# A change to a kernel

A Trainium2 kernel in Tile for eight cores. Each change is traced through the code before it is run; then its result is given, and at the end why.

## The inputs

From the reference program:

~~~python
D_MODEL = 1024
BATCH = 1
SEQ = 1024
DEPTH = 2
HEAD_DIM = 64
N_A_LAYERS = DEPTH // 2
N_B_LAYERS = DEPTH - N_A_LAYERS
MEM_LEN = 256
MEM_HEADS = 4
MEM_W = MEM_HEADS * HEAD_DIM
CONV_W = D_MODEL - MEM_W
CONV_K = 31
NSA_HEADS = (D_MODEL - MEM_W) // HEAD_DIM
NSA_W = NSA_HEADS * HEAD_DIM
NSA_KV_GROUPS = 2
HEADS_PER_GROUP = NSA_HEADS // NSA_KV_GROUPS
CMP_L = 32
CMP_STRIDE = 16
CMP_HID = 256
SEL_L = 64
N_SEL = 16
WIN = 512
Q_BLOCK = 128
D_FF = 4 * D_MODEL
KV_W = 6 * NSA_KV_GROUPS * HEAD_DIM
A_IN_W = 2 * CONV_W + MEM_W
B_IN_W = NSA_W + MEM_W + 3 * NSA_HEADS
kernel_name = 'yoco_conformer_nsa_hybrid'
~~~

The reference program's inputs, by name, type and shape, before any split over the cores:

~~~text
x: bfloat16 [1, 1024, 1024]
mem: bfloat16 [1, 256, 1024]
norm_mix_g: bfloat16 [2, 1024]
norm_mlp_g: bfloat16 [2, 1024]
mem_norm_g: bfloat16 [1024]
w_mem_kv: bfloat16 [2, 1024, 512]
mem_q_norm_g: bfloat16 [2, 64]
mem_k_norm_g: bfloat16 [2, 64]
w_out: bfloat16 [2, 1024, 1024]
w_mlp_in: bfloat16 [2, 1024, 4096]
w_mlp_out: bfloat16 [2, 4096, 1024]
a_w_in: bfloat16 [1, 1024, 1792]
a_b_glu: bfloat16 [1, 1536]
a_dw: bfloat16 [1, 31, 768]
a_dw_b: bfloat16 [1, 768]
a_ln_g: bfloat16 [1, 768]
a_ln_b: bfloat16 [1, 768]
b_w_in: bfloat16 [1, 1024, 1060]
b_gate_b: bfloat16 [1, 36]
b_q_norm_g: bfloat16 [1, 64]
kv_norm_g: bfloat16 [1024]
w_kv: bfloat16 [1024, 768]
k_norm_g: bfloat16 [3, 64]
cmp_pe_k: bfloat16 [32, 64]
cmp_pe_v: bfloat16 [32, 64]
cmp_w1_k: bfloat16 [2048, 256]
cmp_w2_k: bfloat16 [256, 64]
cmp_w1_v: bfloat16 [2048, 256]
cmp_w2_v: bfloat16 [256, 64]
~~~

## The kernel

This version passes the check below. Parts that the changes do not touch are left out, as marked.

~~~python
import numpy as np
import ml_dtypes
from concourse import mybir
import concourse.bass as bass
F32 = mybir.dt.float32
BF = mybir.dt.bfloat16
F16 = mybir.dt.float16
I32 = mybir.dt.int32
AF = mybir.ActivationFunctionType
ALU = mybir.AluOpType
AX = mybir.AxisListType
ALL = [list(range(8))]
NEG = -1.0e30
PAD = -60000.0
def input_shard_spec():
    return {}
def _tables():
    bf = ml_dtypes.bfloat16
    q = np.arange(128)
    causal = np.where(q[None, :] <= q[:, None], 0.0, NEG)
    far = np.where(q[None, :] > q[:, None], 0.0, NEG)
    n = np.arange(64)
# ... lines 23 to 36 left out
    flags[0, :, 0] = 0.0
    return static_bf, static_h, percore.astype(bf), flags
def kernel(tc, ins, outs):
    nc = tc.nc
    V, S, G, T = nc.vector, nc.scalar, nc.gpsimd, nc.tensor
# ... lines 42 to 48 left out
    with es:
        cp = es.enter_context(tc.sbuf_pool(name="cp", bufs=1))
        wk = es.enter_context(tc.sbuf_pool(name="wk", bufs=1))
        pp = es.enter_context(tc.psum_pool(name="pp", bufs=1))
        def big(shape=(128, 2, 512), dt=F32, name="pbig"):
            return pp.tile(list(shape), dt, tag="big", bufs=2, name=name)
        def small(shape=(128, 512), dt=F32, name="psm"):
            return pp.tile(list(shape), dt, tag="sm", bufs=3, name=name)
        def outp(shape=(128, 6, 65), dt=F32, name="po"):
            return pp.tile(list(shape), dt, tag="po", bufs=1, name=name)
        def slot(shape, dt, name):
            return cp.tile(list(shape), dt, tag="r8", bufs=7, name=name)
        def ring(shape, name):
            return cp.tile(list(shape), BF, tag="ring", bufs=7, name=name)
        pid = nc.sync.partition_id()
        x = ins["x"]
        dma = nc.sync.dma_start
        xm = cp.tile([128, 1024], BF, tag="xm", name="xm")
        dma(out=xm[:], in_=x[0, bass.ds(pid * 128, 128), :])
        xh = cp.tile([32, 1024], BF, tag="mixT", name="xh")
        dma(out=xh[:], in_=x[0, bass.ds((pid * 128 + 992) % 1024, 32), :])
        gb = {}
        def load_g(name, ap):
            t = cp.tile([128, 1024], BF, tag="gb", bufs=2, name="g_" + name)
            dma(out=t[:], in_=ap.partition_broadcast(128))
            gb[name] = t
        load_g("mix0", ins["norm_mix_g"][0, :])
        hb = cp.tile([128, 384], F16, name="hb")
        dma(out=hb[:], in_=d_h[:, :])
        id16, ones16, par16 = hb[:, 0:128], hb[:, 128:256], hb[:, 256:384]
        cb = cp.tile([128, 128 * 6], BF, name="cb")
        dma(out=cb[:], in_=d_bf[:, :])
        idb = cb[:, 0:128]
        causT, farT = cb[:, 128:256], cb[:, 256:384]
        caus, far = cb[:, 384:512], cb[:, 512:640]
        onesb = cb[:, 640:768]
        dw_rows = wk.tile([31, 768], BF, tag="q16", name="dw_rows")
        dma(out=dw_rows[:], in_=ins["a_dw"][0, :, :])
        pv_rows = cp.tile([30, 128], BF, name="pv_rows")
        dma(out=pv_rows[0:12, :], in_=ins["a_b_glu"][0, :].rearrange("(r c) -> r c", c=128))
        dma(out=pv_rows[12:18, :], in_=ins["a_dw_b"][0, :].rearrange("(r c) -> r c", c=128))
        dma(out=pv_rows[18:24, :], in_=ins["a_ln_g"][0, :].rearrange("(r c) -> r c", c=128))
        dma(out=pv_rows[24:30, :], in_=ins["a_ln_b"][0, :].rearrange("(r c) -> r c", c=128))
        fl = cp.tile([128, 8], F32, name="fl")
        dma(out=fl[:], in_=d_fl[bass.ds(pid, 1), :, :].rearrange("o p f -> (o p) f"))
        dwb = wk.tile([1, 768], BF, tag="ctmp", bufs=1, name="dwb")
        dma(out=dwb[:], in_=ins["a_dw_b"][0:1, :])
        a_w = ins["a_w_in"][0, :, :].rearrange("(k p) n -> p k n", p=128)
        awq = cp.tile([128, 8, 256], BF, tag="r4", bufs=3, name="awq")
        dma(out=awq[:], in_=a_w[:, :, 1536:1792])
        aw = []
        for i in range(3):
            w = slot([128, 8, 2, 256], BF, f"aw{i}")
            for b in range(2):
                dma(out=w[:, :, b, :], in_=a_w[:, :, b * 768 + i * 256 : b * 768 + (i + 1) * 256])
            aw.append(w)
        memx = cp.tile([128, 2, 1024], BF, tag="r4", bufs=3, name="memx")
        dma(out=memx[:], in_=ins["mem"][0, :, :].rearrange("(a p) d -> p a d", p=128))
        load_g("mem", ins["mem_norm_g"][:])
        gh = cp.tile([128, 9, 64], BF, name="gh")
        for i, ap in enumerate(
            [
                ins["mem_q_norm_g"][0, :],
# ... lines 112 to 119 left out
        ):
            dma(out=gh[:, i, :], in_=ap.partition_broadcast(128))
        wmk = []
        for l in range(2):
            w = slot([128, 8, 512], BF, f"wmk{l}")
            dma(out=w[:], in_=ins["w_mem_kv"][l, :, :].rearrange("(k p) n -> p k n", p=128))
            wmk.append(w)
        load_g("mlp0", ins["norm_mlp_g"][0, :])
        def load_wout(l):
            v = ins["w_out"][l, :, :].rearrange("(k p) n -> p k n", p=128)
            us = []
            for i in range(2):
                w = ring([128, 4, 1024], f"wo{l}_{i}")
                dma(out=w[:], in_=v[:, 4 * i : 4 * i + 4, :])
                us.append(w)
            return us
        def load_mlp(l):
            vi = ins["w_mlp_in"][l, :, :].rearrange("(k p) n -> p k n", p=128)
            vo = ins["w_mlp_out"][l, :, :].rearrange("(f p) n -> p f n", p=128)
            wi, wo = [], []
            for i in range(8):
                w = ring([128, 8, 512], f"wi{l}_{i}")
                dma(out=w[:], in_=vi[:, :, i * 512 : (i + 1) * 512])
                wi.append(w)
            for i in range(8):
                w = ring([128, 16, 256], f"wp{l}_{i}")
                dma(out=w[:], in_=vo[:, (i % 2) * 16 : (i % 2 + 1) * 16, (i // 2) * 256 : (i // 2 + 1) * 256])
                wo.append(w)
            return wi, wo
        mhalf = cp.tile([128, 1], F32, name="mhalf")
        V.memset(mhalf[:], -0.5)
        def rsqrt(dst, src, eps):
            p, n = src.shape
            ve = wk.tile([128, 16], F32, tag="ve", bufs=2, name="ve")
            V.tensor_scalar(out=ve[0:p, 0:n], in0=src, scalar1=eps, scalar2=None, op0=ALU.add)
            G.tensor_tensor(out=dst, in0=ve[0:p, 0:n], in1=mhalf[0:p, :].to_broadcast([p, n]), op=ALU.pow)
        def rms_rows(src, n, tag):
            p = src.shape[0]
            jk = wk.tile([128, 1024], BF, tag="junk", bufs=2, name="jk")
            ss = wk.tile([128, 1], F32, tag="ss", bufs=4, name="ss")
            S.activation(jk[0:p, 0:n], src, AF.Square, scale=float(n) ** -0.5, accum_out=ss[0:p, :])
            rs = wk.tile([128, 1], F32, tag="rs", bufs=6, name="rs")
            rsqrt(rs[0:p, :], ss[0:p, :], 1e-6)
            return rs
        def norm16(src, rs, g):
            p = src.shape[0]
            h = wk.tile([128, 1024], F16, tag="h16", bufs=2, name="h16")
            V.scalar_tensor_tensor(out=h[0:p, :], in0=src, scalar=rs[0:p, :], in1=g[0:p, :], op0=ALU.mult, op1=ALU.mult)
            return h
        def norm_split(src, rs, g):
            h32 = cp.tile([128, 1024], F32, tag="xres", bufs=2, name="h32")
            V.scalar_tensor_tensor(out=h32[:], in0=src, scalar=rs[:, :], in1=g[:, :], op0=ALU.mult, op1=ALU.mult)
            hi = wk.tile([128, 1024], F16, tag="h16", bufs=2, name="hi")
            S.copy(hi[:], h32[:])
            lo = wk.tile([128, 1024], F16, tag="junk", bufs=2, name="lo")
            V.tensor_tensor(out=lo[:], in0=h32[:], in1=hi[:], op=ALU.subtract)
            return hi, lo
        def headnorm(src3, nh, gap, out3, out_lo=None):
            sq = wk.tile([128, 8, 64], F32, tag="hsq", bufs=1, name="hsq")
            S.activation(sq[:, 0:nh, :], src3, AF.Square, scale=0.125)
            ss = wk.tile([128, 16], F32, tag="hss", bufs=2, name="hss")
            V.tensor_reduce(out=ss[:, 0:nh], in_=sq[:, 0:nh, :], axis=AX.X, op=ALU.add)
            rs = wk.tile([128, 16], F32, tag="hrs", bufs=2, name="hrs")
            rsqrt(rs[:, 0:nh], ss[:, 0:nh], 1e-6)
            tmp = wk.tile([128, 8, 64], F32, tag="htmp", bufs=1, name="htmp")
            V.tensor_tensor(
                out=tmp[:, 0:nh, :], in0=src3, in1=rs[:, 0:nh].unsqueeze(2).to_broadcast([128, nh, 64]), op=ALU.mult
            )
            gbc = gap.unsqueeze(1).to_broadcast([128, nh, 64])
            if out_lo is None:
                V.tensor_tensor(out=out3, in0=tmp[:, 0:nh, :], in1=gbc, op=ALU.mult)
            else:
                V.tensor_tensor(out=tmp[:, 0:nh, :], in0=tmp[:, 0:nh, :], in1=gbc, op=ALU.mult)
                V.tensor_copy(out3, tmp[:, 0:nh, :])
                V.tensor_tensor(out=out_lo, in0=tmp[:, 0:nh, :], in1=out3, op=ALU.subtract)
        rs_m = rms_rows(xm[:], 1024, "m")
        h_m, h_ml = norm_split(xm[:], rs_m, gb["mix0"])
        rs_h = rms_rows(xh[:], 1024, "h")
        h_h = norm16(xh[:], rs_h, gb["mix0"])
        hT = cp.tile([128, 8, 160], F16, tag="hTt", bufs=2, name="hT")
        hTl = cp.tile([128, 8, 128], F16, tag="hTt", bufs=2, name="hTl")
        def transpose8(h, p, evac):
            pt = small([128, 8, 128], F16, "ptr")
            for k in range(8):
                T.transpose(pt[:, k, 0:p], h[0:p, k * 128 : (k + 1) * 128], id16[0:p, 0:p])
            evac(pt)
        def ev_main(pt):
            V.tensor_copy(hT[:, 0:4, 32:160], pt[:, 0:4, :])
            S.copy(hT[:, 4:8, 32:160], pt[:, 4:8, :])
        transpose8(h_m, 128, ev_main)
        transpose8(h_ml, 128, lambda pt: S.copy(hTl[:], pt[:]))
        transpose8(h_h, 32, lambda pt: V.tensor_copy(hT[:, :, 0:32], pt[:, :, 0:32]))
        pvt = small([128, 256], BF, "pvt")
        T.transpose(pvt[:, 0:30], pv_rows[:, :], idb[0:30, 0:30])
        pv = cp.tile([128, 30], F32, name="pv")
        V.tensor_copy(pv[:], pvt[:, 0:30])
        dwt = small([128, 6, 32], BF, "dwt")
        for j in range(6):
            T.transpose(dwt[:, j, 0:31], dw_rows[:, j * 128 : (j + 1) * 128], idb[0:31, 0:31])
        dwT = cp.tile([128, 6, 31], F32, name="dwT")
        V.tensor_scalar(out=dwT[:], in0=dwt[:, :, 0:31], scalar1=0.5, scalar2=None, op0=ALU.mult)
        bgh = cp.tile([128, 6], F32, name="bgh")
        V.tensor_scalar(out=bgh[:], in0=pv[:, 6:12], scalar1=0.5, scalar2=None, op0=ALU.mult)
        lnp = cp.tile([128, 12], F32, name="lnp")
        V.tensor_scalar(out=lnp[:], in0=pv[:, 18:30], scalar1=0.5, scalar2=None, op0=ALU.mult)
        V.tensor_scalar(out=gh[:, 0:3, :], in0=gh[:, 0:3, :], scalar1=0.125, scalar2=None, op0=ALU.mult)
        dgs = []
        for j in range(6):
            dg = ring([128, 31, 128], f"dg{j}")
            for k in range(31):
                if j % 3 == 2:
                    S.activation(dg[:, k, :], idb, AF.Copy, scale=dwT[:, j, k : k + 1])
                else:
                    V.tensor_scalar(out=dg[:, k, :], in0=idb, scalar1=dwT[:, j, k : k + 1], scalar2=None, op0=ALU.mult)
            dgs.append(dg)
        wo0 = load_wout(0)
        pq = small([128, 256], F32, "pq")
        for k in range(8):
            T.matmul(pq[:], hT[:, k, 32:160], awq[:, k, :], start=(k == 0), stop=False)
            T.matmul(pq[:], hTl[:, k, :], awq[:, k, :], start=False, stop=(k == 7))
        qm0 = wk.tile([128, 4, 2, 64], F16, tag="qm0", name="qm0")
        headnorm(pq[:].rearrange("p (h d) -> p h d", h=4), 4, gh[:, 0, :], qm0[:, :, 0, :], qm0[:, :, 1, :])
        vT = cp.tile([128, 6, 160], F16, tag="v2", name="vT")
        pcv = big((128, 2, 512), F32, "pcv")
        pcf = pcv[:].rearrange("p a b -> p (a b)")
        for b, (c0, c1) in enumerate(((0, 512), (512, 768))):
            T.matmul(pcf[:, c0:c1], onesb[0:1, :], dwb[:, c0:c1], start=True, stop=False, skip_group_check=True)
        for j in range(6):
            ub = small([128, 2, 160], F32, "ub")
            for b in range(2):
                for k in range(8):
                    T.matmul(ub[:, b, :], aw[j // 2][:, k, b, (j % 2) * 128 : (j % 2 + 1) * 128], hT[:, k, :], start=(b == 0 and k == 0), stop=(k == 7), skip_group_check=True)
            th = wk.tile([128, 160], F32, tag="th", bufs=2, name="th")
            S.activation(th[:], ub[:, 1, :], AF.Tanh, bias=bgh[:, j : j + 1], scale=0.5)
            ua = wk.tile([128, 160], F32, tag="ua", bufs=2, name="ua")
            S.activation(ua[:], ub[:, 0, :], AF.Identity, bias=pv[:, j : j + 1])
            V.scalar_tensor_tensor(out=vT[:, j, :], in0=th[:], scalar=1.0, in1=ua[:], op0=ALU.add, op1=ALU.mult)
            G.tensor_scalar(out=vT[:, j, 0:32], in0=vT[:, j, 0:32], scalar1=fl[:, 0:1], scalar2=None, op0=ALU.mult)
            for k in range(31):
                T.matmul(pcf[:, j * 128 : (j + 1) * 128], vT[:, j, 2 + k : 130 + k], dgs[j][:, k, :], start=False, stop=(k == 30 and j in (3, 5)), skip_group_check=True)
        bst = wk.tile([128, 3, 6], F32, tag="bst", name="bst")
        for i in range(3):
            V.bn_stats(out=bst[:, i, :], in_=pcf[:, i * 256 : (i + 1) * 256])
        mv_ = wk.tile([128, 2], F32, tag="mv", name="mv_")
        V.bn_aggr(out=mv_[:], in_=bst[:].rearrange("p a b -> p (a b)"))
        rl = wk.tile([128, 1], F32, tag="rl", name="rl")
        rsqrt(rl[:], mv_[:, 1:2], 1e-5)
        nb = wk.tile([128, 1], F32, tag="nb", name="nb")
        V.scalar_tensor_tensor(out=nb[:], in0=mv_[:, 0:1], scalar=-1.0, in1=rl[:], op0=ALU.mult, op1=ALU.mult)
        yn = wk.tile([128, 768], F16, tag="h16", bufs=2, name="yn")
        V.tensor_scalar(out=yn[:, 0:384], in0=pcf[:, 0:384], scalar1=mv_[:, 0:1], scalar2=rl[:], op0=ALU.subtract, op1=ALU.mult)
        S.activation(yn[:, 384:768], pcf[:, 384:768], AF.Identity, bias=nb[:], scale=rl[:])
        pyt = small([128, 6, 128], F16, "pyt")
        for j in range(6):
            T.transpose(pyt[:, j, :], yn[:, j * 128 : (j + 1) * 128], id16)
        yy = wk.tile([128, 6, 128], F16, tag="yy", bufs=1, name="yy")
        ty = wk.tile([128, 6, 128], F16, tag="ty", bufs=1, name="ty")
        mixT = cp.tile([128, 8, 128], F16, tag="mixT", name="mixT0")
        for j in range(6):
            S.activation(ty[:, j, :], pyt[:, j, :], AF.Tanh, bias=lnp[:, 6 + j : 7 + j], scale=lnp[:, j : j + 1])
            V.tensor_scalar(out=yy[:, j, :], in0=pyt[:, j, :], scalar1=lnp[:, j : j + 1], scalar2=lnp[:, 6 + j : 7 + j], op0=ALU.mult, op1=ALU.add)
            if j % 3 == 2:
                V.scalar_tensor_tensor(out=mixT[:, j - 2 : j + 1, :], in0=ty[:, j - 2 : j + 1, :], scalar=1.0, in1=yy[:, j - 2 : j + 1, :], op0=ALU.add, op1=ALU.mult)
        memT = cp.tile([128, 8, 256], F16, tag="r4", bufs=3, name="memT")
        memTl = cp.tile([128, 8, 256], F16, tag="r4", bufs=3, name="memTl")
        for a in range(2):
            rs_a = rms_rows(memx[:, a, :], 1024, "mem")
            h_a, h_al = norm_split(memx[:, a, :], rs_a, gb["mem"])
            def ev_mem(pt, dst, a=a):
                V.tensor_copy(dst[:, 0:4, a * 128 : (a + 1) * 128], pt[:, 0:4, :])
                S.copy(dst[:, 4:8, a * 128 : (a + 1) * 128], pt[:, 4:8, :])
# ... lines 291 to 293 left out
        def mem_kv(l):
            split = l == 0
            if split:
                kd = cp.tile([128, 4, 256], F16, tag="km0", name="kd")
            km = cp.tile([66, 4, 256], F16, tag="km", name=f"km{l}")
            G.memset(km[64:66, :, :], 0.0)
            G.memset(km[64:65, :, :], 1.0)
            vm = cp.tile([128, 2, 4, 65], F16, tag="vm", name=f"vm{l}")
            G.memset(vm[:, :, :, 64:65], 1.0)
            for a in range(2):
                asl = slice(a * 128, (a + 1) * 128)
                pm = small([128, 512], F32, "pm")
                for k in range(8):
                    T.matmul(pm[:], memT[:, k, asl], wmk[l][:, k, :], start=(k == 0), stop=(k == 7 and not split), skip_group_check=True)
                if split:
                    for k in range(8):
                        T.matmul(pm[:, 0:256], memTl[:, k, asl], wmk[l][:, k, 0:256], start=False, stop=(k == 7), skip_group_check=True)
                S.copy(vm[:, a, :, 0:64], pm[:, 256:512].rearrange("p (h d) -> p h d", h=4))
                src = pm[:, 0:256].rearrange("p (h d) -> p h d", h=4)
                if split:
                    kn = wk.tile([128, 4, 3, 64], F16, tag="kn0", bufs=1, name="kn0")
# ... lines 315 to 323 left out
                else:
                    kn = wk.tile([128, 4, 64], F16, tag="kn", bufs=1, name="kn")
# ... lines 326 to 333 left out
        def q_transposed(q16, nh, name):
            qt = cp.tile([66, nh, 128], F16, tag=name, name=name)
            V.memset(qt[64:66, 0:nh, :], 1.0)
            V.memset(qt[64:65, 0:nh, :], 0.0)
            for c0 in range(0, nh, 8):
                n = min(8, nh - c0)
                pt = small([128, 8, 128], F16, "pqt")
                for h in range(n):
                    T.transpose(pt[0:64, h, :], q16[:, c0 + h, :], id16)
                V.tensor_copy(qt[0:64, c0 : c0 + n, :], pt[0:64, 0:n, :])
            return qt
        def with_max(qt, h0, nh, m):
            qa = wk.tile([66, 6, 128], F16, tag="qa", bufs=2, name="qa")
            G.tensor_copy(qa[:, 0:nh, :], qt[:, h0 : h0 + nh, :])
            nm = wk.tile([128, 6], F16, tag="nm", bufs=3, name="nm")
            V.tensor_scalar(out=nm[:, 0:nh], in0=m[:, 0:nh], scalar1=PAD, scalar2=-1.0, op0=ALU.max, op1=ALU.mult)
            per = (nh + 1) // 2
            for b in range(2):
                pr = small([128, 512], F32, "pr")
                for i in range(per):
                    T.matmul(pr[64:65, i * 128 : (i + 1) * 128], nm[:, b * per + i : b * per + i + 1], id16, start=True, stop=True)
                S.copy(qa[64:65, b * per : (b + 1) * per, :].rearrange("p h q -> p (h q)"), pr[64:65, 0 : per * 128])
            return qa, per
        def weighted(nh, qa, per, tiles, k_of, v_of, mask_of, np_=128):
            po = outp()
            for kt in range(tiles):
# ... lines 360 to 366 left out
                pt = wk.tile([128, 2, 384], F16, tag="pt", bufs=3, name="pt")
# ... lines 368 to 378 left out
        def recip_sum(po, nh):
            rc = wk.tile([128, 6], F32, tag="rc", bufs=3, name="rc")
            V.tensor_scalar(out=rc[:, 0:nh], in0=po[:, 0:nh, 64], scalar1=1e-30, scalar2=None, op0=ALU.max)
            V.reciprocal(out=rc[:, 0:nh], in_=rc[:, 0:nh])
            return rc
        def mem_attention(l, qts, out3):
            pairs = list(zip(Kmem[l], qts))
            pm = big((128, 4, 256), F32, "pms")
            for h in range(4):
                for i, (kt_, q) in enumerate(pairs):
                    n = 128 if i + 1 < len(pairs) else 65
                    T.matmul(pm[:, h, :], q[0:n, h, :], kt_[0:n, h, :], start=(i == 0), stop=(i + 1 == len(pairs)))
            m = wk.tile([128, 6], F32, tag="m6", bufs=3, name="m6")
            V.tensor_reduce(out=m[:, 0:4], in_=pm[:], axis=AX.X, op=ALU.max)
            qa, per = with_max(qts[-1], 0, 4, m)
            pairs[-1] = (Kmem[l][-1], qa)
            po = outp()
            for kt in range(2):
                st = big((128, 2, 512), F32, "st")
                for h in range(4):
                    for i, (kt_, q) in enumerate(pairs):
                        n = 128 if i + 1 < len(pairs) else 65
                        T.matmul(st[:, h // 2, (h % 2) * 128 : (h % 2 + 1) * 128], kt_[0:n, h, kt * 128 : (kt + 1) * 128], q[0:n, h, :], start=(i == 0), stop=(i + 1 == len(pairs)))
                pt = wk.tile([128, 2, 384], F16, tag="pt", bufs=3, name="pt")
                S.activation(pt[:, :, 0:256], st[:, :, 0:256], AF.Exp)
                for h in range(4):
                    T.matmul(po[:, h, :], pt[:, h // 2, (h % 2) * 128 : (h % 2 + 1) * 128], Vmem[l][:, kt, h, :], start=(kt == 0 and h == 0), stop=(kt == 1), skip_group_check=True)
            rc = recip_sum(po, 4)
            V.tensor_tensor(out=out3, in0=po[:, 0:4, 0:64], in1=rc[:, 0:4].unsqueeze(2).to_broadcast([128, 4, 64]), op=ALU.mult)
        pqt = small([128, 4, 128], F16, "pqt0")
        for h in range(4):
            T.transpose(pqt[:, h, :], qm0[:, h, :, :].rearrange("p a d -> p (a d)"), id16)
        qt0 = cp.tile([128, 4, 128], F16, name="qt0")
        V.tensor_copy(qt0[:], pqt[:])
        qth = cp.tile([66, 4, 128], F16, tag="qtm", name="qth")
        V.memset(qth[64:66, :, :], 0.0)
        S.copy(qth[0:64, :, :], pqt[0:64, :, :])
        mo = wk.tile([128, 4, 64], F16, tag="mo", bufs=2, name="mo")
        mem_attention(0, (qt0, qth), mo[:])
        ptm = small([128, 8, 128], F16, "ptm")
        for i in range(2):
            T.transpose(ptm[:, i, :], mo[:, 2 * i : 2 * i + 2, :].rearrange("p h d -> p (h d)"), id16)
        V.tensor_copy(mixT[:, 6:8, :], ptm[:, 0:2, :])
        def out_proj(mixT, wo, xin, name):
            px = big((128, 2, 512), F32, "px")
            for b in range(2):
                for k in range(8):
                    T.matmul(px[:, b, :], mixT[:, k, :], wo[k // 4][:, k % 4, b * 512 : (b + 1) * 512], start=(k == 0), stop=(k == 7))
            xo = cp.tile([128, 1024], F32, tag="xres", bufs=2, name=name)
            V.tensor_tensor(out=xo[:], in0=px[:].rearrange("p a b -> p (a b)"), in1=xin, op=ALU.add)
            return xo
        x1 = out_proj(mixT, wo0, xm[:], "x1")
        def mlp(l, xin, g, wi, wo, finish):
            rs = rms_rows(xin, 1024, "mlp")
            h = norm16(xin, rs, g)
            hm = cp.tile([128, 8, 128], F16, tag="hTt", bufs=2, name="hm")
            transpose8(h, 128, ev_to(hm))
            hid = slot([128, 32, 128], F16, f"hid{l}")
            for u in range(8):
                ph = small([128, 4, 128], F32, "ph")
                for f in range(4):
                    for k in range(8):
                        T.matmul(ph[:, f, :], wi[u][:, k, f * 128 : (f + 1) * 128], hm[:, k, :], start=(k == 0), stop=(k == 7))
                r_ = wk.tile([128, 4, 128], F16, tag="relu", bufs=2, name="relu")
                S.activation(r_[:], ph[:], AF.Relu)
                V.tensor_tensor(out=hid[:, 4 * u : 4 * u + 4, :], in0=r_[:], in1=r_[:], op=ALU.mult)
            for c in range(4):
                px = small([128, 256], F32, "pmo")
                for f in range(32):
                    T.matmul(px[:], hid[:, f, :], wo[2 * c + f // 16][:, f % 16, :], start=(f == 0), stop=(f == 31))
                finish(c, px)
        def ev_to(dst):
            def f(pt):
                V.tensor_copy(dst[:, 0:4, :], pt[:, 0:4, :])
                S.copy(dst[:, 4:8, :], pt[:, 4:8, :])
            return f
        mlp0 = load_mlp(0)
        x2 = cp.tile([128, 1024], F32, tag="xres", bufs=2, name="x2")
        def fin0(c, px):
            cs = slice(c * 256, (c + 1) * 256)
            V.tensor_tensor(out=x2[:, cs], in0=px[:], in1=x1[:, cs], op=ALU.add)
        load_g("kv", ins["kv_norm_g"][:])
        load_g("mix1", ins["norm_mix_g"][1, :])
        kvv = ins["w_kv"][:, :].rearrange("(k p) n -> p k n", p=128)
        bwv = ins["b_w_in"][0, :, :].rearrange("(k p) n -> p k n", p=128)
        wkvA = slot([128, 8, 512], BF, "wkvA")
        wkvB = cp.tile([128, 8, 256], BF, tag="r4", bufs=3, name="wkvB")
        wbs = [slot([128, 8, 512], BF, f"wb{i}") for i in range(2)]
        wbg = cp.tile([128, 8, 36], BF, name="wbg")
        dma(out=wkvA[:], in_=kvv[:, :, 256:768])
        dma(out=wkvB[:], in_=kvv[:, :, 0:256])
        for i in range(2):
            dma(out=wbs[i][:], in_=bwv[:, :, i * 512 : (i + 1) * 512])
        dma(out=wbg[:], in_=bwv[:, :, 1024:1060])
        gateb = cp.tile([128, 36], BF, name="gateb")
        dma(out=gateb[:], in_=ins["b_gate_b"][0, :].partition_broadcast(128))
        pc_t = cp.tile([128, 192], BF, name="pc_t")
        dma(out=pc_t[:], in_=d_pc[bass.ds(pid, 1), :, :].rearrange("o p f -> (o p) f"))
        mlp(0, x1[:], gb["mlp0"], mlp0[0], mlp0[1], fin0)
        w1, w2 = [], []
        for nm_ in ("k", "v"):
            w = slot([128, 16, 256], BF, "w1" + nm_)
            dma(out=w[:], in_=ins["cmp_w1_" + nm_][:, :].rearrange("(k p) n -> p k n", p=128))
            w1.append(w)
            w = cp.tile([128, 2, 64], BF, name="w2" + nm_)
            dma(out=w[:], in_=ins["cmp_w2_" + nm_][:, :].rearrange("(k p) n -> p k n", p=128))
            w2.append(w)
        pe_rows = cp.tile([16, 2, 128], BF, name="pe_rows")
        for i, nm_ in enumerate(("k", "v")):
            dma(out=pe_rows[:, i, :], in_=ins["cmp_pe_" + nm_][:, :].rearrange("(a b) d -> a (b d)", b=2))
        load_g("mlp1", ins["norm_mlp_g"][1, :])
        rs_x = rms_rows(x2[:], 1024, "x2")
        h_kv = norm16(x2[:], rs_x, gb["kv"])
        hkT = cp.tile([128, 8, 128], F16, tag="hTt", bufs=2, name="hkT")
        transpose8(h_kv, 128, ev_to(hkT))
        pkv = big((128, 2, 512), F32, "pkv")
        for b, (c0, c1) in enumerate(((256, 768), (0, 256))):
            for k in range(8):
                T.matmul(pkv[:, b, 0 : c1 - c0], hkT[:, k, :], (wkvA, wkvB)[b][:, k, :], start=(k == 0), stop=(k == 7))
        kk = wk.tile([128, 4, 64], F16, tag="kk", name="kk")
        headnorm(pkv[:, 0, 0:128].rearrange("p (h d) -> p h d", h=2), 2, gh[:, 6, :], kk[:, 0:2, :])
        headnorm(pkv[:, 0, 256:384].rearrange("p (h d) -> p h d", h=2), 2, gh[:, 7, :], kk[:, 2:4, :])
        vsend = wk.tile([128, 256], F16, tag="vsend", bufs=3, name="vsend")
        S.copy(vsend[:, 0:128], pkv[:, 0, 128:256])
        S.copy(vsend[:, 128:256], pkv[:, 0, 384:512])
        csend0 = wk.tile([128, 256], F16, tag="vsend", bufs=3, name="csend0")
# ... lines 505 to 508 left out
        ksend = wk.tile([64, 4, 128], F16, tag="ksend", name="ksend")
        V.tensor_copy(ksend[:], pk[0:64, :, :])
        pcs = small([128, 4, 64], F32, "pcs")
        for i in range(4):
            for p in range(2):
                T.matmul(pcs[64 * p : 64 * p + 64, i, :], csend0[:, i * 64 : (i + 1) * 64], par16[:, p * 64 : (p + 1) * 64], start=True, stop=True)
        csend = wk.tile([128, 4, 64], F16, tag="vsend", bufs=3, name="csend")
        V.tensor_copy(csend[:], pcs[:])
        Kgs = []
        for i in range(2):
            Kg = slot([66, 15, 256], F16, "Kg")
            G.memset(Kg[0:64, 0:7, :], 0.0)
            G.memset(Kg[64:66, 0:7, :], PAD)
            G.memset(Kg[64:66, 7:15, :], 0.0)
            G.memset(Kg[64:65, :, :], 1.0)
            Kgs.append(Kg)
        Vg = slot([128, 15, 256], F16, "Vg")
        G.memset(Vg[:, 0:7, :], 0.0)
        Cg = cp.tile([128, 8, 256], F16, tag="r4", bufs=3, name="Cg")
        def allgather(dst, src, pat="R p f -> S p R f", sizes=None):
            with tc.collective(replica_groups=ALL, shared_outs=[dst], sems=1) as cc:
                (r,) = cc.sems
                inc = cc.remote_dma_broadcast_einops(dst, src, remote_sem=r, repeat=pat, sizes=sizes)
                cc.wait_inc(r, inc, acquire=[dst])
        for i in range(2):
            allgather(Kgs[i][0:64, 7:15, :], ksend[:, 2 * i : 2 * i + 2, :].rearrange("p i t -> p (i t)"))
        allgather(Vg[:, 7:15, :], vsend[:])
        allgather(Cg[:], csend[:].rearrange("p i t -> p (i t)"))
        h_q = norm16(x2[:], rs_x, gb["mix1"])
        hqT = cp.tile([128, 8, 128], F16, tag="hTt", bufs=2, name="hqT")
        transpose8(h_q, 128, ev_to(hqT))
        pu = big((128, 2, 512), F32, "pu")
        for b in range(2):
            for k in range(8):
                T.matmul(pu[:, b, :], hqT[:, k, :], wbs[b][:, k, :], start=(k == 0), stop=(k == 7))
        pg = small([128, 36], F32, "pg")
        for k in range(8):
            T.matmul(pg[:], hqT[:, k, :], wbg[:, k, :], start=(k == 0), stop=(k == 7))
        gates = cp.tile([128, 12, 3], F32, name="gates")
        gf = gates[:].rearrange("p h b -> p (h b)")
        V.tensor_tensor(out=gf, in0=pg[:], in1=gateb[:], op=ALU.add)
        S.activation(gf, gf, AF.Tanh, scale=0.5)
        V.tensor_scalar(out=gf, in0=gf, scalar1=1.0, scalar2=0.5, op0=ALU.add, op1=ALU.mult)
        u3 = pu[:].rearrange("p a (h d) -> p (a h) d", d=64)
        q16 = wk.tile([128, 12, 64], F16, tag="q16", name="q16")
        for c0 in (0, 6):
            headnorm(u3[:, c0 : c0 + 6, :], 6, gh[:, 2, :], q16[:, c0 : c0 + 6, :])
        qm1 = wk.tile([128, 4, 64], F16, tag="mo", bufs=2, name="qm1")
        headnorm(u3[:, 12:16, :], 4, gh[:, 1, :], qm1[:])
# ... lines 558 to 560 left out
        mix1 = cp.tile([128, 1024], F16, tag="xm", name="mix1")
        mem_attention(1, (qtm1,), mix1[:, 768:1024].rearrange("p (h d) -> p h d", h=4))
        dv = V.partition_id()
        dg_ = G.partition_id()
        Ka = slot([66, 4, 1024], F16, "Ka")
        for i in range(4):
            V.tensor_copy(Ka[:, i, :].rearrange("p (r t) -> p r t", t=128), Kgs[i // 2][:, bass.ds(dv, 8), (i % 2) * 128 : (i % 2 + 1) * 128])
        Vs = cp.tile([128, 8, 2, 65], F16, tag="v2", name="Vs")
        Vw = cp.tile([128, 5, 2, 65], F16, name="Vw")
# ... lines 570 to 574 left out
        acc = cp.tile([128, 12, 64], F32, tag="c3", name="acc")
        def combine(po, g, br, first):
            rc = recip_sum(po, 6)
            V.tensor_tensor(out=rc[:, 0:6], in0=rc[:, 0:6], in1=gates[:, g * 6 : g * 6 + 6, br], op=ALU.mult)
            dst = acc[:, g * 6 : g * 6 + 6, :]
            bc = rc[:, 0:6].unsqueeze(2).to_broadcast([128, 6, 64])
            if first:
                V.tensor_tensor(out=dst, in0=po[:, :, 0:64], in1=bc, op=ALU.mult)
            else:
                tmp = wk.tile([128, 6, 64], F32, tag="ctmp", bufs=1, name="ctmp")
                V.tensor_tensor(out=tmp[:], in0=po[:, :, 0:64], in1=bc, op=ALU.mult)
                G.tensor_tensor(out=dst, in0=dst, in1=tmp[:], op=ALU.add)
        def branch(br, g, nk, koff, kidx, mask, v_of, mask_of, first):
            m2 = wk.tile([128, 6, 2], F32, tag="m12", bufs=3, name="m2")
            half = nk // 2
            for h in range(6):
                for i in range(2):
                    o = i * half
                    pf = small([128, 512], F32, "ps1")
                    ms_ = [(c - o, mk) for c, mk in mask if o <= c < o + half]
                    T.matmul(pf[:, 0:half], qt1[:, g * 6 + h, :], Ka[:, kidx, koff + o : koff + o + half], start=True, stop=not ms_, skip_group_check=True)
# ... lines 596 to 598 left out
            m = wk.tile([128, 6], F32, tag="m6", bufs=3, name="m6")
# ... lines 600 to 610 left out
        peT = cp.tile([128, 2, 16], BF, name="peT")
# ... lines 612 to 617 left out
        hb_c = cp.tile([128, 4], F32, name="hb_c")
        V.tensor_copy(hb_c[:], pb[:, :, 0])
        C2 = cp.tile([128, 4, 520], F16, tag="r4", bufs=3, name="C2")
# ... lines 621 to 634 left out
        uu = wk.tile([128, 4, 128], F32, tag="hsq", bufs=1, name="uu")
        for i in range(4):
            V.tensor_scalar(out=uu[:, i, :], in0=phid[:, i, :], scalar1=hb_c[:, i : i + 1], scalar2=None, op0=ALU.add)
        u2 = wk.tile([128, 4, 128], F32, tag="htmp", bufs=1, name="u2")
        G.tensor_tensor(out=u2[:], in0=uu[:], in1=uu[:], op=ALU.mult)
        G.tensor_scalar(out=u2[:], in0=u2[:], scalar1=0.044715, scalar2=1.0, op0=ALU.mult, op1=ALU.add)
        G.tensor_tensor(out=u2[:], in0=u2[:], in1=uu[:], op=ALU.mult)
        S.activation(u2[:], u2[:], AF.Tanh, scale=0.7978845608028654)
        ge = wk.tile([128, 4, 128], F16, tag="relu", bufs=2, name="ge")
        V.scalar_tensor_tensor(out=ge[:], in0=u2[:], scalar=1.0, in1=uu[:], op0=ALU.add, op1=ALU.mult)
# ... lines 645 to 650 left out
        kc_raw = wk.tile([128, 1, 64], F32, tag="kc_raw", name="kc_raw")
        V.tensor_scalar(out=kc_raw[:, 0, :], in0=pkc[:, 0, :], scalar1=0.5, scalar2=None, op0=ALU.mult)
        kc16 = wk.tile([128, 1, 64], F16, tag="kc16", name="kc16")
        headnorm(kc_raw[:], 1, gh[:, 5, :], kc16[:])
        Vc = cp.tile([64, 2, 65], F16, name="Vc")
        G.memset(Vc[:, :, 64:65], 1.0)
        V.tensor_scalar(out=Vc[:, :, 0:64], in0=pkc[0:64, 1:3, :], scalar1=0.5, scalar2=None, op0=ALU.mult)
        pkt = small([128, 128], F16, "pkt")
        T.transpose(pkt[0:64, :], kc16[:, 0, :], id16)
        Kc = cp.tile([66, 2, 64], F16, name="Kc")
        V.memset(Kc[64:66, :, :], 0.0)
        V.memset(Kc[64:65, :, :], 1.0)
        V.tensor_copy(Kc[0:64, :, :], pkt[0:64, :].rearrange("p (g n) -> p g n", g=2))
        for g in range(2):
            ps = small([128, 6, 64], F32, "psc")
            T.matmul(ps[:], idb, pc_t[:, 0:64].unsqueeze(1).to_broadcast([128, 6, 64]), start=True, stop=False, skip_group_check=True)
            for h in range(6):
                T.matmul(ps[:, h, :], qt1[:, g * 6 + h, :], Kc[:, g, :], start=False, stop=(h == 5), skip_group_check=True)
            m = wk.tile([128, 6], F32, tag="m6", bufs=3, name="m6")
            V.tensor_reduce(out=m[:], in_=ps[:], axis=AX.X, op=ALU.max)
            qa, per = with_max(qt1, g * 6, 6, m)
            po = weighted(6, qa, per, 1, lambda kt, b, g=g: Kc[:, g, :], lambda kt, h, g=g: Vc[:, g, :], lambda kt: pc_t[0:64, 64:192], 64)
            combine(po, g, 0, False)
        V.tensor_copy(mix1[:, 0:768], acc[:].rearrange("p h d -> p (h d)"))
        mixT1 = cp.tile([128, 8, 128], F16, tag="mixT", name="mixT1")
        transpose8(mix1, 128, ev_to(mixT1))
        wo1 = load_wout(1)
        mlp1 = load_mlp(1)
        x3 = out_proj(mixT1, wo1, x2[:], "x3")
        out_v = outs[0][0, :, :].rearrange("(r t) d -> t r d", r=8)
        def fin1(c, px):
            cs = slice(c * 256, (c + 1) * 256)
            ob = wk.tile([128, 256], BF, tag="vsend", bufs=3, name="ob")
            V.tensor_tensor(out=ob[:], in0=px[:], in1=x3[:, cs], op=ALU.add)
            fin = cp.tile([128, 8, 256], BF, tag="r4", bufs=3, name="fin")
            allgather(fin[:], ob[:])
            dma(out=out_v[:, :, cs], in_=fin[:])
        mlp(1, x3[:], gb["mlp1"], mlp1[0], mlp1[1], fin1)
~~~

## The check

Each version is built for the chip and then run in the instruction-level simulator with its race detector on. The run must end, and the outputs must be finite and agree with the reference within bounds. A version can fail by a data race, a semaphore race, a deadlock, NaN or inf, wrong values, a read of memory that it has not written, or a refusal by the build. The simulator fills memory that was never written with NaN and refuses most reads of bytes that still belong to an earlier tile. Tile gives a tile its slot at its first write; tiles of one tag take their slots in the order in which the code first writes them, while other ready work may be reordered; a deadlock over slots is found when the kernel is built.

## Change 1, to the kernel above

~~~diff
--- before.py
+++ after.py
@@ -57,9 +57,9 @@
         def outp(shape=(128, 6, 65), dt=F32, name="po"):
             return pp.tile(list(shape), dt, tag="po", bufs=1, name=name)
         def slot(shape, dt, name):
-            return cp.tile(list(shape), dt, tag="r8", bufs=7, name=name)
+            return cp.tile(list(shape), dt, tag="r8", bufs=13, name=name)
         def ring(shape, name):
-            return cp.tile(list(shape), BF, tag="ring", bufs=7, name=name)
+            return slot(shape, BF, name)
         pid = nc.sync.partition_id()
         x = ins["x"]
         dma = nc.sync.dma_start
@@ -96,12 +96,6 @@
         a_w = ins["a_w_in"][0, :, :].rearrange("(k p) n -> p k n", p=128)
         awq = cp.tile([128, 8, 256], BF, tag="r4", bufs=3, name="awq")
         dma(out=awq[:], in_=a_w[:, :, 1536:1792])
-        aw = []
-        for i in range(3):
-            w = slot([128, 8, 2, 256], BF, f"aw{i}")
-            for b in range(2):
-                dma(out=w[:, :, b, :], in_=a_w[:, :, b * 768 + i * 256 : b * 768 + (i + 1) * 256])
-            aw.append(w)
         memx = cp.tile([128, 2, 1024], BF, tag="r4", bufs=3, name="memx")
         dma(out=memx[:], in_=ins["mem"][0, :, :].rearrange("(a p) d -> p a d", p=128))
         load_g("mem", ins["mem_norm_g"][:])
@@ -120,16 +114,28 @@
         ):
             dma(out=gh[:, i, :], in_=ap.partition_broadcast(128))
         wmk = []
-        for l in range(2):
+        def load_wmk(l):
             w = slot([128, 8, 512], BF, f"wmk{l}")
             dma(out=w[:], in_=ins["w_mem_kv"][l, :, :].rearrange("(k p) n -> p k n", p=128))
             wmk.append(w)
+        load_wmk(0)
+        aw = []
+        for i in range(3):
+            w = slot([128, 8, 2, 256], BF, f"aw{i}")
+            for b in range(2):
+                dma(out=w[:, :, b, :], in_=a_w[:, :, b * 768 + i * 256 : b * 768 + (i + 1) * 256])
+            aw.append(w)
         load_g("mlp0", ins["norm_mlp_g"][0, :])
+        gate = [None]
+        def touch(w):
+            if gate[0] is not None:
+                G.tensor_copy(w[0:1, 0, 0:1], gate[0])
         def load_wout(l):
             v = ins["w_out"][l, :, :].rearrange("(k p) n -> p k n", p=128)
             us = []
             for i in range(2):
                 w = ring([128, 4, 1024], f"wo{l}_{i}")
+                touch(w)
                 dma(out=w[:], in_=v[:, 4 * i : 4 * i + 4, :])
                 us.append(w)
             return us
@@ -139,10 +145,12 @@
             wi, wo = [], []
             for i in range(8):
                 w = ring([128, 8, 512], f"wi{l}_{i}")
+                touch(w)
                 dma(out=w[:], in_=vi[:, :, i * 512 : (i + 1) * 512])
                 wi.append(w)
             for i in range(8):
                 w = ring([128, 16, 256], f"wp{l}_{i}")
+                touch(w)
                 dma(out=w[:], in_=vo[:, (i % 2) * 16 : (i % 2 + 1) * 16, (i // 2) * 256 : (i // 2 + 1) * 256])
                 wo.append(w)
             return wi, wo
@@ -216,7 +224,7 @@
         dwt = small([128, 6, 32], BF, "dwt")
         for j in range(6):
             T.transpose(dwt[:, j, 0:31], dw_rows[:, j * 128 : (j + 1) * 128], idb[0:31, 0:31])
-        dwT = cp.tile([128, 6, 31], F32, name="dwT")
+        dwT = cp.tile([128, 6, 31], BF, name="dwT")
         V.tensor_scalar(out=dwT[:], in0=dwt[:, :, 0:31], scalar1=0.5, scalar2=None, op0=ALU.mult)
         bgh = cp.tile([128, 6], F32, name="bgh")
         V.tensor_scalar(out=bgh[:], in0=pv[:, 6:12], scalar1=0.5, scalar2=None, op0=ALU.mult)
@@ -226,60 +234,21 @@
         dgs = []
         for j in range(6):
             dg = ring([128, 31, 128], f"dg{j}")
-            for k in range(31):
-                if j % 3 == 2:
-                    S.activation(dg[:, k, :], idb, AF.Copy, scale=dwT[:, j, k : k + 1])
-                else:
-                    V.tensor_scalar(out=dg[:, k, :], in0=idb, scalar1=dwT[:, j, k : k + 1], scalar2=None, op0=ALU.mult)
+            V.tensor_tensor(
+                out=dg[:],
+                in0=idb.unsqueeze(1).to_broadcast([128, 31, 128]),
+                in1=dwT[:, j, :].unsqueeze(2).to_broadcast([128, 31, 128]),
+                op=ALU.mult,
+            )
             dgs.append(dg)
         wo0 = load_wout(0)
+        mixT = cp.tile([128, 8, 128], F16, tag="mixT", name="mixT0")
         pq = small([128, 256], F32, "pq")
         for k in range(8):
             T.matmul(pq[:], hT[:, k, 32:160], awq[:, k, :], start=(k == 0), stop=False)
             T.matmul(pq[:], hTl[:, k, :], awq[:, k, :], start=False, stop=(k == 7))
         qm0 = wk.tile([128, 4, 2, 64], F16, tag="qm0", name="qm0")
         headnorm(pq[:].rearrange("p (h d) -> p h d", h=4), 4, gh[:, 0, :], qm0[:, :, 0, :], qm0[:, :, 1, :])
-        vT = cp.tile([128, 6, 160], F16, tag="v2", name="vT")
-        pcv = big((128, 2, 512), F32, "pcv")
-        pcf = pcv[:].rearrange("p a b -> p (a b)")
-        for b, (c0, c1) in enumerate(((0, 512), (512, 768))):
-            T.matmul(pcf[:, c0:c1], onesb[0:1, :], dwb[:, c0:c1], start=True, stop=False, skip_group_check=True)
-        for j in range(6):
-            ub = small([128, 2, 160], F32, "ub")
-            for b in range(2):
-                for k in range(8):
-                    T.matmul(ub[:, b, :], aw[j // 2][:, k, b, (j % 2) * 128 : (j % 2 + 1) * 128], hT[:, k, :], start=(b == 0 and k == 0), stop=(k == 7), skip_group_check=True)
-            th = wk.tile([128, 160], F32, tag="th", bufs=2, name="th")
-            S.activation(th[:], ub[:, 1, :], AF.Tanh, bias=bgh[:, j : j + 1], scale=0.5)
-            ua = wk.tile([128, 160], F32, tag="ua", bufs=2, name="ua")
-            S.activation(ua[:], ub[:, 0, :], AF.Identity, bias=pv[:, j : j + 1])
-            V.scalar_tensor_tensor(out=vT[:, j, :], in0=th[:], scalar=1.0, in1=ua[:], op0=ALU.add, op1=ALU.mult)
-            G.tensor_scalar(out=vT[:, j, 0:32], in0=vT[:, j, 0:32], scalar1=fl[:, 0:1], scalar2=None, op0=ALU.mult)
-            for k in range(31):
-                T.matmul(pcf[:, j * 128 : (j + 1) * 128], vT[:, j, 2 + k : 130 + k], dgs[j][:, k, :], start=False, stop=(k == 30 and j in (3, 5)), skip_group_check=True)
-        bst = wk.tile([128, 3, 6], F32, tag="bst", name="bst")
-        for i in range(3):
-            V.bn_stats(out=bst[:, i, :], in_=pcf[:, i * 256 : (i + 1) * 256])
-        mv_ = wk.tile([128, 2], F32, tag="mv", name="mv_")
-        V.bn_aggr(out=mv_[:], in_=bst[:].rearrange("p a b -> p (a b)"))
-        rl = wk.tile([128, 1], F32, tag="rl", name="rl")
-        rsqrt(rl[:], mv_[:, 1:2], 1e-5)
-        nb = wk.tile([128, 1], F32, tag="nb", name="nb")
-        V.scalar_tensor_tensor(out=nb[:], in0=mv_[:, 0:1], scalar=-1.0, in1=rl[:], op0=ALU.mult, op1=ALU.mult)
-        yn = wk.tile([128, 768], F16, tag="h16", bufs=2, name="yn")
-        V.tensor_scalar(out=yn[:, 0:384], in0=pcf[:, 0:384], scalar1=mv_[:, 0:1], scalar2=rl[:], op0=ALU.subtract, op1=ALU.mult)
-        S.activation(yn[:, 384:768], pcf[:, 384:768], AF.Identity, bias=nb[:], scale=rl[:])
-        pyt = small([128, 6, 128], F16, "pyt")
-        for j in range(6):
-            T.transpose(pyt[:, j, :], yn[:, j * 128 : (j + 1) * 128], id16)
-        yy = wk.tile([128, 6, 128], F16, tag="yy", bufs=1, name="yy")
-        ty = wk.tile([128, 6, 128], F16, tag="ty", bufs=1, name="ty")
-        mixT = cp.tile([128, 8, 128], F16, tag="mixT", name="mixT0")
-        for j in range(6):
-            S.activation(ty[:, j, :], pyt[:, j, :], AF.Tanh, bias=lnp[:, 6 + j : 7 + j], scale=lnp[:, j : j + 1])
-            V.tensor_scalar(out=yy[:, j, :], in0=pyt[:, j, :], scalar1=lnp[:, j : j + 1], scalar2=lnp[:, 6 + j : 7 + j], op0=ALU.mult, op1=ALU.add)
-            if j % 3 == 2:
-                V.scalar_tensor_tensor(out=mixT[:, j - 2 : j + 1, :], in0=ty[:, j - 2 : j + 1, :], scalar=1.0, in1=yy[:, j - 2 : j + 1, :], op0=ALU.add, op1=ALU.mult)
         memT = cp.tile([128, 8, 256], F16, tag="r4", bufs=3, name="memT")
         memTl = cp.tile([128, 8, 256], F16, tag="r4", bufs=3, name="memTl")
         for a in range(2):
@@ -419,6 +388,46 @@
         for i in range(2):
             T.transpose(ptm[:, i, :], mo[:, 2 * i : 2 * i + 2, :].rearrange("p h d -> p (h d)"), id16)
         V.tensor_copy(mixT[:, 6:8, :], ptm[:, 0:2, :])
+        vT = cp.tile([128, 6, 160], F16, tag="v2", name="vT")
+        pcv = big((128, 2, 512), F32, "pcv")
+        pcf = pcv[:].rearrange("p a b -> p (a b)")
+        for b, (c0, c1) in enumerate(((0, 512), (512, 768))):
+            T.matmul(pcf[:, c0:c1], onesb[0:1, :], dwb[:, c0:c1], start=True, stop=False, skip_group_check=True)
+        for j in range(6):
+            ub = small([128, 2, 160], F32, "ub")
+            for b in range(2):
+                for k in range(8):
+                    T.matmul(ub[:, b, :], aw[j // 2][:, k, b, (j % 2) * 128 : (j % 2 + 1) * 128], hT[:, k, :], start=(b == 0 and k == 0), stop=(k == 7), skip_group_check=True)
+            th = wk.tile([128, 160], F32, tag="th", bufs=2, name="th")
+            S.activation(th[:], ub[:, 1, :], AF.Tanh, bias=bgh[:, j : j + 1], scale=0.5)
+            ua = wk.tile([128, 160], F32, tag="ua", bufs=2, name="ua")
+            S.activation(ua[:], ub[:, 0, :], AF.Identity, bias=pv[:, j : j + 1])
+            V.scalar_tensor_tensor(out=vT[:, j, :], in0=th[:], scalar=1.0, in1=ua[:], op0=ALU.add, op1=ALU.mult)
+            G.tensor_scalar(out=vT[:, j, 0:32], in0=vT[:, j, 0:32], scalar1=fl[:, 0:1], scalar2=None, op0=ALU.mult)
+            for k in range(31):
+                T.matmul(pcf[:, j * 128 : (j + 1) * 128], vT[:, j, 2 + k : 130 + k], dgs[j][:, k, :], start=False, stop=(k == 30 and j in (3, 5)), skip_group_check=True)
+        bst = wk.tile([128, 3, 6], F32, tag="bst", name="bst")
+        for i in range(3):
+            V.bn_stats(out=bst[:, i, :], in_=pcf[:, i * 256 : (i + 1) * 256])
+        mv_ = wk.tile([128, 2], F32, tag="mv", name="mv_")
+        V.bn_aggr(out=mv_[:], in_=bst[:].rearrange("p a b -> p (a b)"))
+        rl = wk.tile([128, 1], F32, tag="rl", name="rl")
+        rsqrt(rl[:], mv_[:, 1:2], 1e-5)
+        nb = wk.tile([128, 1], F32, tag="nb", name="nb")
+        V.scalar_tensor_tensor(out=nb[:], in0=mv_[:, 0:1], scalar=-1.0, in1=rl[:], op0=ALU.mult, op1=ALU.mult)
+        yn = wk.tile([128, 768], F16, tag="h16", bufs=2, name="yn")
+        V.tensor_scalar(out=yn[:, 0:384], in0=pcf[:, 0:384], scalar1=mv_[:, 0:1], scalar2=rl[:], op0=ALU.subtract, op1=ALU.mult)
+        S.activation(yn[:, 384:768], pcf[:, 384:768], AF.Identity, bias=nb[:], scale=rl[:])
+        pyt = small([128, 6, 128], F16, "pyt")
+        for j in range(6):
+            T.transpose(pyt[:, j, :], yn[:, j * 128 : (j + 1) * 128], id16)
+        yy = wk.tile([128, 6, 128], F16, tag="yy", bufs=1, name="yy")
+        ty = wk.tile([128, 6, 128], F16, tag="ty", bufs=1, name="ty")
+        for j in range(6):
+            S.activation(ty[:, j, :], pyt[:, j, :], AF.Tanh, bias=lnp[:, 6 + j : 7 + j], scale=lnp[:, j : j + 1])
+            V.tensor_scalar(out=yy[:, j, :], in0=pyt[:, j, :], scalar1=lnp[:, j : j + 1], scalar2=lnp[:, 6 + j : 7 + j], op0=ALU.mult, op1=ALU.add)
+            if j % 3 == 2:
+                V.scalar_tensor_tensor(out=mixT[:, j - 2 : j + 1, :], in0=ty[:, j - 2 : j + 1, :], scalar=1.0, in1=yy[:, j - 2 : j + 1, :], op0=ALU.add, op1=ALU.mult)
         def out_proj(mixT, wo, xin, name):
             px = big((128, 2, 512), F32, "px")
             for b in range(2):
@@ -433,7 +442,7 @@
             h = norm16(xin, rs, g)
             hm = cp.tile([128, 8, 128], F16, tag="hTt", bufs=2, name="hm")
             transpose8(h, 128, ev_to(hm))
-            hid = slot([128, 32, 128], F16, f"hid{l}")
+            hid = cp.tile([128, 32, 128], F16, tag="hk", name=f"hid{l}")
             for u in range(8):
                 ph = small([128, 4, 128], F32, "ph")
                 for f in range(4):
@@ -469,6 +478,7 @@
         dma(out=wkvB[:], in_=kvv[:, :, 0:256])
         for i in range(2):
             dma(out=wbs[i][:], in_=bwv[:, :, i * 512 : (i + 1) * 512])
+        load_wmk(1)
         dma(out=wbg[:], in_=bwv[:, :, 1024:1060])
         gateb = cp.tile([128, 36], BF, name="gateb")
         dma(out=gateb[:], in_=ins["b_gate_b"][0, :].partition_broadcast(128))
@@ -534,6 +544,9 @@
             allgather(Kgs[i][0:64, 7:15, :], ksend[:, 2 * i : 2 * i + 2, :].rearrange("p i t -> p (i t)"))
         allgather(Vg[:, 7:15, :], vsend[:])
         allgather(Cg[:], csend[:].rearrange("p i t -> p (i t)"))
+        gate[0] = Cg[0:1, 0, 0:1]
+        wo1 = load_wout(1)
+        mlp1 = load_mlp(1)
         h_q = norm16(x2[:], rs_x, gb["mix1"])
         hqT = cp.tile([128, 8, 128], F16, tag="hTt", bufs=2, name="hqT")
         transpose8(h_q, 128, ev_to(hqT))
@@ -562,7 +575,7 @@
         mem_attention(1, (qtm1,), mix1[:, 768:1024].rearrange("p (h d) -> p h d", h=4))
         dv = V.partition_id()
         dg_ = G.partition_id()
-        Ka = slot([66, 4, 1024], F16, "Ka")
+        Ka = cp.tile([66, 4, 1024], F16, tag="hk", name="Ka")
         for i in range(4):
             V.tensor_copy(Ka[:, i, :].rearrange("p (r t) -> p r t", t=128), Kgs[i // 2][:, bass.ds(dv, 8), (i % 2) * 128 : (i % 2 + 1) * 128])
         Vs = cp.tile([128, 8, 2, 65], F16, tag="v2", name="Vs")
@@ -674,8 +687,6 @@
         V.tensor_copy(mix1[:, 0:768], acc[:].rearrange("p h d -> p (h d)"))
         mixT1 = cp.tile([128, 8, 128], F16, tag="mixT", name="mixT1")
         transpose8(mix1, 128, ev_to(mixT1))
-        wo1 = load_wout(1)
-        mlp1 = load_mlp(1)
         x3 = out_proj(mixT1, wo1, x2[:], "x3")
         out_v = outs[0][0, :, :].rearrange("(r t) d -> t r d", r=8)
         def fin1(c, px):
~~~

### Trace

1. The hunks in order.
 - `slot` gets `bufs=13`, and `ring` now calls `slot`, so tag `r8` replaces `r8`x7 plus `ring`x7.
 - The `aw` loads move behind `wmk0`; `wmk1` becomes a later call, `load_wmk(1)`.
 - `gate`/`touch` add a GpSimd copy of one element into each new `wo`, `wi` and `wp` tile once `gate` is set.
 - `dwT` changes F32 to BF, and each `dg` comes from one `V.tensor_tensor` instead of 31 scaled copies.
 - The `mixT` handle is created earlier, and the conv block moves behind memory attention (tags `v2`, `big`, `sm`, `h16`).
 - `hid` and `Ka` leave `r8` for a new tag `hk`, one buffer.
 - `load_wmk(1)` sits after the `wb` loads.
 - `wo1`/`mlp1` loads move up, behind the gathers, with `gate[0] = Cg[0:1, 0, 0:1]`.

2. Space. The largest `r8` tile is 8·512·2 = 8192 bytes per partition (`dg` is 31·128·2 = 7936, `Kg` 15·256·2 = 7680). Before: 14·8192 = 114688. After: 13·8192 + 8192 for `hk` = 114688. `dwT` shrinks from 744 to 372 bytes. No growth.

3. Order of first writes in `r8`: `wmk0` 1, `aw0..2` 2-4, `dg0..5` 5-10, `wo0` 11-12, `wi0_0..7` 13-20, `wp0_0..7` 21-28, `wkvA` 29, `wb0`, `wb1` 30-31, `wmk1` 32, `w1k`, `w1v` 33-34, `Kg` 35-36, `Vg` 37, `wo1` 38-39, `wi1` 40-47, `wp1` 48-55. Tile n can be placed when at most 12 earlier ones are still live.

4. First trips: does 14 (`wi0_1`) wait for something behind it? It needs one release, `wmk0`, whose reader is `mem_kv(0)` using `memT`. The `aw` and `dg` tiles fall free after the conv matmuls and `wo0` after `x1`. All their loads precede 13, so nothing ahead of them on the sync queue depends on 14.

5. Middle: `wp0_7` (28) needs 15 releases: the first 12 and `wi0_0..2`. The loop `for u in range(8)` reads `wi` in order and needs no `wp` tile yet. `wi0_7` (20) needs only 7, so it arrives before its use. `wkvA` to `wmk1` (29-32) need 16 to 19 releases, up to `wi0_6`; no earlier instruction waits for them. `w1v` (34) needs 21 and `Vg` (37) needs 24, all met as `mlp(0)` retires its `wp` tiles.

6. Last: while `wo1`/`mlp1` load, the long-lived tiles are `wb0`, `wb1`, `wmk1`, `w1k`, `w1v`, two `Kg` and `Vg`: eight. Once `wkvA` is done, five slots take 38-42, so `wi1_3` (43) waits. `wb` is freed by the `pu` matmuls, whose inputs are `hqT` and `wbs`; `norm16(x2[:], rs_x, ...)` uses the earlier `rs_x`. `Kg` is freed by the `Ka` copies, and `Ka` no longer takes an `r8` slot. `w1` is freed by the compression. After `x3` frees `wo1`, sixteen weights share thirteen slots, and the last three wait for `wi1_0..2`, read first in `mlp(1)`. No `r8` tile is first written after `wp1_7`. The slot order has no cycle.

7. Can `touch` block GpSimd? `G.tensor_copy(w[0:1, 0, 0:1], gate[0])` for `wi1_3` must wait for a slot, and `headnorm` for `q16` and `qm1` needs `G.tensor_tensor(... op=ALU.pow)` on that engine, as does the K side of `mem_kv(1)`. In strict code order on that queue, a touch waiting for `wmk1` would stand in front of work that leads to its release. A write without a slot is not ready, however, and the scheduler may place other ready work, so the `pow` goes ahead of it. The touches among themselves are bound to code order. This closes by the stated scheduling rule, and it remains the most exposed place.

8. Is the same true on the sync queue? After the `wo1`/`mlp1` loads the next printed sync transfer is `dma(out=out_v[:, :, cs], in_=fin[:])`, reached when `mlp(1)` is finishing. By then every weight load has been issued.

9. Does `gate` hold `Cg` too long? The touch of `wp1_7` reads `Cg`, so its `r4` slot stays taken into `mlp(1)`. The `r4` order is `awq`, `memx`, `memT`, `memTl`, `wkvB`, `Cg`, `C2`, four `fin`. At `C2`, the `wkvB` slot is free. At `fin`, two slots remain besides `Cg`. `wp1_7` needs only `wi1` releases, never a `fin`, so no ring forms between the two tags.

10. Touch operands: both are [1, 1], SBUF to SBUF on partition 0, F16 to BF; GpSimd reaches SBUF. `Cg` is read after `cc.wait_inc(r, inc, acquire=[dst])`. The weight DMA rewrites the touched element; that overlap is a write-after-write, tracked by Tile, so the transfer starts after the copy. The copy itself waits for the earlier tile's release, and that wait carries over to the DMA. A real weight replaces the dummy value before any matmul reads it.

11. `dwT` in BF: is a tap rounded? `dw_rows` is BF, the transpose passes BF on, and halving a bf16 value is exact apart from subnormals. The old F32 tap times identity was stored to a BF `dg`, so the products match. The new operands are [128, 31, 128] by `idb.unsqueeze(1)` and `dwT[:, j, :].unsqueeze(2)`, both in SBUF and both starting at partition 0. The Trainium skill's VectorE page warns of two SBUF inputs starting in different quadrants; here they agree. All 31 taps of `dwT[:, j, :]` are written by the `tensor_scalar` before the first `dg`.

12. The moved conv. It reads `hT`, `aw`, `dgs`, `dwb`, `fl`, `pv`, `bgh` and `lnp`, all written earlier under those names. `hT` keeps its `hTt` slot until the conv; the next `hTt` tile is `hm` in `mlp(0)`, behind it. The mixing tile is created before `V.tensor_copy(mixT[:, 6:8, :], ...)`, and `xh`, the former tenant of the tag, was read before. Columns 0:6 come from the conv and 6:8 from the copy, so all eight are written before `out_proj`.

13. PSUM. `big` has two buffers and now runs `pms`, `st`, `st`, `pcv`, `px`; `st` is released by its `Exp` and `pms` by its maximum. The group flags of `pcf` are unchanged: one start per bank (0:512, 512:768), later taps with `start=False`. The PSUM page says the start clears bits over the bank's quadrants; `onesb[0:1, :]` is 128 wide, so each bank's columns are written on all 128 partitions before accumulation. Tile does not share a live bank.

14. `hk`: `hid0`, then `Ka`, then `hid1`, each 8192 bytes. `hid0` is done when `mlp(0)` has filled `x2`, well before `Ka`. `Ka` ends with the branches, before `hid1`. `Ka` does not need `hid1`.

15. `wmk[1]`: is it appended before use? `load_wmk(1)` runs before `mlp(0)`. The call of `mem_kv(1)` is not printed; tag `km` has one buffer and `mem_attention(1, ...)` stands much later, with three lines left out just before it. No printed line places the call earlier.

16. Cross-core: the four gathers keep their order on every core, and `Kg`, `Vg` and `Cg` are reused only after `wait_inc` and their local reads. The added reader of `Cg` delays a release and removes no wait.

17. Weighing: no fault is found. The riskiest new access is the touch of `wi1_3` and its successors, waiting for slots on the engine that also computes `pow`; step 7 closes it by readiness. A build-time slot deadlock there is the main alternative. The forecast is a pass.

Verdict before the run: it passes the check (chance of passing: 79 in 100).

### Result

The version passed the check.

## Why change 1 passed

A near version deadlocked:

~~~text
concourse.bass_interp.DeadlockException: Deadlock detected!
Tile g_mlp1_1413 (needed by I-1414, InstDMACopy from kernel.py::73) is waiting for a slot of tag 'gb' of pool 'cp' (bufs=2); all of that tag's slots are held by g_kv_936, g_mix1_938.
Tile relu_1083 (needed by I-1084, InstActivation from kernel.py::452) is waiting for a slot of tag 'relu' (without tag= or offset=, a tile's tag is its name) of pool 'wk' (bufs=2); all of that tag's slots are held by relu_1011, relu_1047.
Tile ph_1158 (needed by I-1159, InstMatmult from kernel.py::450) is waiting for a slot of tag 'sm' of pool 'pp' (bufs=3); all of that tag's slots are held by ph_1050, ph_1086, ph_1122.
[cut]
~~~

From that version to this one:

~~~diff
--- before.py
+++ after.py
@@ -58,5 +58,5 @@
             return pp.tile(list(shape), dt, tag="po", bufs=1, name=name)
         def slot(shape, dt, name):
-            return cp.tile(list(shape), dt, tag="r8", bufs=14, name=name)
+            return cp.tile(list(shape), dt, tag="r8", bufs=13, name=name)
         def ring(shape, name):
             return slot(shape, BF, name)
@@ -443,5 +443,5 @@
             hm = cp.tile([128, 8, 128], F16, tag="hTt", bufs=2, name="hm")
             transpose8(h, 128, ev_to(hm))
-            hid = slot([128, 32, 128], F16, f"hid{l}")
+            hid = cp.tile([128, 32, 128], F16, tag="hk", name=f"hid{l}")
             for u in range(8):
                 ph = small([128, 4, 128], F32, "ph")
@@ -576,5 +576,5 @@
         dv = V.partition_id()
         dg_ = G.partition_id()
-        Ka = slot([66, 4, 1024], F16, "Ka")
+        Ka = cp.tile([66, 4, 1024], F16, tag="hk", name="Ka")
         for i in range(4):
             V.tensor_copy(Ka[:, i, :].rearrange("p (r t) -> p r t", t=128), Kgs[i // 2][:, bass.ds(dv, 8), (i % 2) * 128 : (i % 2 + 1) * 128])
~~~

The place most likely to break is `hid` inside `mlp(0)`. The line that keeps it right is `hid = cp.tile([128, 32, 128], F16, tag="hk", name=f"hid{l}")`.

The rule, from the check's text, is that tiles of one tag get slots in the code's first-write order. In the near version `hid` is an `r8` tile. The 32 `r8` tiles written before it are `wmk0`, three `aw`, six `dg`, two `wo0`, sixteen `mlp0` weights, `wkvA`, two `wb` and `wmk1`. With `bufs=14`, tile 33 needs 19 releases. `mem_kv(0)` supplies one (`wmk0`), the conv nine (`aw` and `dg`) and `x1` two (`wo0`): 12.

Every further `wi0` release comes from the `ph` matmuls, which stop without `hid`. Two `relu` tiles wait to be squared into `hid`, and three `ph` tiles wait for a `relu`. Five units have run, so five `wi0` are free: 17 in all.

The message shows this: `relu_1083` waits behind `relu_1011` and `relu_1047`, and `ph_1158` behind three `ph` tiles. `g_mlp1_1413` is likely a consequence. `hid` itself is not in the printed part.

With `hk`, `hid0` waits for nothing, so all `wi0` and `wp0` retire. `Ka` in `r8` would be tile 57 behind `wp1`, needing 43 releases, `wo1` among them, while `x3` needs `Ka`: a second cycle.

On a chip. No chip run of this version is shown, and a pass in the simulator leaves that open.

The trace in hindsight. The forecast was right. Steps 5 and 6 decided it: the release counts (15 for `wp0_7`, 24 for `Vg`, five slots for 38-42) recount correctly, and step 6 notes that `Ka` "no longer takes an `r8` slot".

Step 14 orders `hk`'s tenants but leaves out why `hid` had to leave `r8`. Step 5 omits the `ph`, `relu`, `hid` chain that drives the `wi0` releases. Step 17 therefore names `touch` as the riskiest access, while the near run broke at `hid`.

Step 7 rested on the stated scheduling rule and step 15 on left-out lines; the pass settles both doubts for the checker.

To carry over. When separate slot tags are merged and weights are prefetched through the shared one, count for each intermediate tile the releases it needs, and check that none depends on that tile itself, through the bounded tiles that feed it. Keep such a tile in its own tag, as `hk` does for `hid` and `Ka`.
